# A change to a kernel

A Trainium2 kernel in Tile for eight cores. Each change is traced through the code before it is run; then its result is given, and at the end why.

## The inputs

From the reference program:

~~~python
D_MODEL = 1024
BATCH = 1
SEQ = 256
DEPTH = 1
CHUNK = 64
N_MEM = 256
A_HEADS = 8
A_HEAD_DIM = 64
KV_RANK = 128
IDX_HEADS = 8
IDX_DIM = 32
TOPK_MAX = 256
Q_BLOCK = 128
CONV_CH = 512
CONV_WIDTH = 31
C_HEADS = 4
C_HEAD_DIM = 128
N_BRANCH = 3
N_EXPERTS = 32
TOP_K = 4
D_EXPERT = 1024
SWIGLU_LIMIT = 7.0
SWIGLU_ALPHA = 1.702
MOE_BLOCK = 256
LN_EPS = 1e-5
NEG_INF = -1e30
A_SCALE = A_HEAD_DIM ** -0.5
IDX_SCALE = (IDX_HEADS * IDX_DIM) ** -0.5
C_SCALE = C_HEAD_DIM ** -0.5
DN_ALPHA = (2 * DEPTH) ** 0.25
DN_BETA = (8 * DEPTH) ** -0.25
SPLITS = (A_HEADS * A_HEAD_DIM, KV_RANK, IDX_HEADS * IDX_DIM, IDX_DIM, IDX_HEADS,
          2 * CONV_CH, C_HEADS * C_HEAD_DIM, N_BRANCH * D_MODEL)
D_IN = sum(SPLITS)
kernel_name = 'hybrid_dsa_conformer_memory_moe_deepnorm'
_first_inputs = setup_float32
~~~

The reference program's inputs, by name, type and shape, before any split over the cores:

~~~text
x: bfloat16 [1, 256, 1024]
mem: bfloat16 [1, 256, 1024]
ln0_g: bfloat16 [1024]
ln0_b: bfloat16 [1024]
w_in: bfloat16 [1, 1024, 5544]
b_in: bfloat16 [1, 5544]
kv_norm_g: bfloat16 [1, 128]
w_uk: bfloat16 [1, 8, 128, 64]
w_uv: bfloat16 [1, 8, 128, 64]
w_o_a: bfloat16 [1, 512, 1024]
w_dw: bfloat16 [1, 31, 512]
b_dw: bfloat16 [1, 512]
conv_ln_g: bfloat16 [1, 512]
conv_ln_b: bfloat16 [1, 512]
w_pw2: bfloat16 [1, 512, 1024]
b_pw2: bfloat16 [1, 1024]
w_mem_k: bfloat16 [1, 1024, 512]
w_mem_v: bfloat16 [1, 1024, 512]
w_o_c: bfloat16 [1, 512, 1024]
w_out: bfloat16 [1, 1024, 1024]
b_out: bfloat16 [1, 1024]
ln1_g: bfloat16 [1, 1024]
ln1_b: bfloat16 [1, 1024]
w_router: bfloat16 [1, 1024, 32]
b_router: bfloat16 [1, 32]
w1: bfloat16 [1, 32, 1024, 2048]
b1: bfloat16 [1, 32, 2048]
w2: bfloat16 [1, 32, 1024, 1024]
b2: bfloat16 [1, 32, 1024]
ln2_g: bfloat16 [1, 1024]
ln2_b: bfloat16 [1, 1024]
~~~

## The kernel

This version passes the check below.

~~~python
import numpy as np
import ml_dtypes
import concourse.bass as bass
from concourse import mybir
C8 = ("core_a", "core_b", "hbm")
BF = mybir.dt.bfloat16
F32 = mybir.dt.float32
ALU = mybir.AluOpType
ACTF = mybir.ActivationFunctionType
AX = mybir.AxisListType
RG = [list(range(8))]
NB = 2.0 ** 0.25
EPS = 1e-5
A_SCALE = 64 ** -0.5
C_SCALE = 128 ** -0.5
BIG = 1e30
NE, NL = 4, 4
DEPTH = 1 << 20
O_QA, O_CKV, O_QI, O_KI, O_WI, O_GLU, O_QC, O_GATE = 0, 512, 640, 896, 928, 936, 1960, 2472
def input_shard_spec():
    return {
        "x": (None, C8, None),
        "w_uk": (None, C8, None, None),
        "w_o_a": (None, None, C8),
        "w_pw2": (None, None, C8),
        "b_pw2": (None, C8),
        "w_dw": (None, None, C8),
        "b_dw": (None, C8),
        "w_mem_k": (None, None, C8),
        "w_mem_v": (None, None, C8),
        "w_o_c": (None, None, C8),
        "w_out": (None, C8, None),
        "w1": (None, C8, None, None),
        "b1": (None, C8, None),
        "w2": (None, C8, None, None),
        "b2": (None, C8, None),
    }
def _const_bf16():
    p = np.arange(128)
    ident = np.eye(128)
    sel = (p[:, None] % 32 == p[None, :] % 32) * 1.0
    lt = (p[:, None] < p[None, :]) * 1.0
    s64 = (p[:, None] % 64 == np.arange(64)[None, :]) * 1.0
    rq = np.zeros((128, 2, 32))
    for a in range(2):
        rq[p, a, 16 * a + p % 16] = 1.0
    hm = (p[:, None] // 32 == np.arange(4)[None, :]) * 1.0
    t = np.concatenate([ident, sel, lt, s64, rq.reshape(128, 64), hm], axis=1)
    return t.astype(ml_dtypes.bfloat16)
def _core_f32():
    p = np.arange(128)
    m = p % 32
    t = np.zeros((8, 128, 4), np.float32)
    for c in range(8):
        q = 32 * c + m
        t[c, :, 0] = -q
        t[c, :, 1] = 64 * (q // 64) + 63
        for g in range(2):
            h = 4 * g + p // 32
            t[c, :, 2 + g] = -(2.0 ** -(h + 1.0))
    return t
class _InOrder:
    def __init__(self, tc, eng):
        self._tc, self._eng, self.held = tc, eng, True
    def __getattr__(self, name):
        f = getattr(self._eng, name)
        if not callable(f):
            return f
        def call(*a, **k):
            r = f(*a, **k)
            if self.held and hasattr(r, "ins"):
                self._tc.keep_in_program_order(r)
            return r
        return call
def kernel(tc, ins, outs):
    nc = tc.nc
    V, S, T = (_InOrder(tc, e) for e in (nc.vector, nc.scalar, nc.tensor))
    G, SY = nc.gpsimd, nc.sync
    out = outs[0]
    pid = SY.partition_id()
    pidv = nc.vector.partition_id()
    P_ = tc.sbuf_pool(name="pers", bufs=1)
    P = P_.__enter__()
    WE_ = tc.sbuf_pool(name="wearly", bufs=NE)
    WE = WE_.__enter__()
    F_ = tc.sbuf_pool(name="front", bufs=1)
    F = F_.__enter__()
    PS_ = tc.psum_pool(name="psf", bufs=8)
    PS = PS_.__enter__()
    def ps(p=128, n=512, dt=F32):
        return PS.tile([p, n], dt, name="ps")
    ctab = nc.inline_tensor(_const_bf16(), name="ctab")
    qtab = nc.inline_tensor(_core_f32(), name="qtab")
    b_in = ins["b_in"]
    wv = ins["w_in"][0].rearrange("(k p) n -> p k n", p=128)
    sent = []
    def ld(out_, in_, kb):
        d = SY.dma_start(out=out_, in_=in_)
        tc.keep_in_program_order(d)
        sent.append((d, kb * 1024))
        tot, j = 0, len(sent) - 1
        while j >= 0 and tot + sent[j][1] <= DEPTH:
            tot += sent[j][1]
            j -= 1
        if j >= 0:
            tc.add_manual_dep(d.ins, sent[j][0].ins.name,
                              mybir.DependencyInfo(mybir.DependencyClass.Sync, mybir.DependencyReason.DATA),
                              reason="loads in flight")
        return d
    xo = F.tile([128, 256], BF, name="xo")
    ld(xo[:], ins["x"][0].rearrange("m (g f) -> g m f", g=4), 64)
    ct = P.tile([128, 516], BF, name="ct")
    S.dma_start(out=ct[:], in_=ctab[:, :])
    ident, sel, lt = (ct[:, 128 * i:128 * i + 128] for i in range(3))
    s64 = ct[:, 384:448]
    rq = ct[:, 448:512].rearrange("p (a m) -> p a m", a=2)
    hm = ct[:, 512:516]
    tvb = P.tile([128, 7, 256], BF, name="tvb")
    def ldb(i, v):
        ld(tvb[:, i], v.rearrange("(g f) -> g f", g=4).unsqueeze(1).broadcast_to([4, 32, 256]), 64)
    ldb(0, ins["ln0_g"])
    ldb(1, ins["ln0_b"])
    wik = F.tile([128, 8, 424], BF, name="wik")
    for j in range(2):
        ld(wik[:, 4 * j:4 * j + 4], wv[:, 4 * j:4 * j + 4, O_CKV:O_CKV + 424], 424)
    bik = F.tile([1, 424], BF, name="bik")
    ld(bik[:], b_in[:, O_CKV:O_CKV + 424], 1)
    gvb = F.tile([32, 128], BF, name="gvb")
    ld(gvb[:], ins["kv_norm_g"][0].unsqueeze(0).broadcast_to([32, 128]), 8)
    qt = P.tile([128, 4], F32, name="qt")
    ld(qt[:], qtab[bass.ds(pid, 1), :, :].rearrange("o p c -> p (o c)"), 2)
    mem = F.tile([128, 2, 1024], BF, name="mem", tag="mem_s")
    ld(mem[:], ins["mem"][0].rearrange("(a p) d -> p a d", p=128), 512)
    wmk = F.tile([128, 8, 64], BF, name="wmk")
    ld(wmk[:], ins["w_mem_k"][0].rearrange("(k p) n -> p k n", p=128), 256)
    wmv = F.tile([128, 8, 64], BF, name="wmv")
    ld(wmv[:], ins["w_mem_v"][0].rearrange("(k p) n -> p k n", p=128), 256)
    wqa = F.tile([128, 8, 64], BF, name="wqa")
    ld(wqa[:], wv[:, :, bass.ds(pid * 64 + O_QA, 64)], 256)
    wqc = F.tile([128, 8, 64], BF, name="wqc")
    ld(wqc[:], wv[:, :, bass.ds(pid * 64 + O_QC, 64)], 256)
    wuk = F.tile([128, 64], BF, name="wuk")
    ld(wuk[:], ins["w_uk"][0, 0], 32)
    vr = F.tile([32, 128], BF, name="vr")
    nc.vector.memset(vr[:], 0.0)
    ld(vr[0:1, 0:64], b_in[:, bass.ds(pid * 64 + O_QA, 64)], 1)
    ld(vr[1:4, 0:64], b_in[0, O_GLU:O_GLU + 1536].rearrange("(r n) -> r n", r=3)[:, bass.ds(pid * 64, 64)], 1)
    wgg = F.tile([128, 8, 64], BF, name="wgg")
    ld(wgg[:], wv[:, :, bass.ds(pid * 64 + O_GLU + 512, 64)], 256)
    wga = F.tile([128, 8, 64], BF, name="wga")
    ld(wga[:], wv[:, :, bass.ds(pid * 64 + O_GLU, 64)], 256)
    wdr = F.tile([16, 128], BF, name="wdr")
    nc.vector.memset(wdr[:], 0.0)
    ld(wdr[0:15], ins["w_dw"][0, 0:30].rearrange("(i d) f -> i d f", d=2), 4)
    ld(wdr[15:16, 0:64], ins["w_dw"][0, 30:31], 1)
    ld(vr[4:5, 0:64], ins["b_dw"][:, :], 1)
    ld(vr[5:13, 0:64], ins["conv_ln_g"][0].rearrange("(k p) -> k p", p=64), 1)
    ld(vr[13:21, 0:64], ins["conv_ln_b"][0].rearrange("(k p) -> k p", p=64), 1)
    ld(vr[21:22, :], ins["b_pw2"][:, :], 1)
    ld(vr[22:25, :], b_in[0, O_GATE:].rearrange("(i n) -> i n", i=3)[:, bass.ds(pid * 128, 128)], 1)
    wgt = F.tile([128, 8, 3, 128], BF, name="wgt")
    for i in range(3):
        ld(wgt[:, :, i], wv[:, :, bass.ds(pid * 128 + O_GATE + 1024 * i, 128)], 512)
    wuv = F.tile([128, 8, 64], BF, name="wuv")
    ld(wuv[:], ins["w_uv"][0].rearrange("h r d -> r h d"), 256)
    wpb = F.tile([64, 8, 128], BF, name="wpw")
    ld(wpb[:], ins["w_pw2"][0].rearrange("(k p) n -> p k n", p=64), 256)
    wob, wcb = (F.tile([128, 4, 128], BF, name=n) for n in ("woa", "woc"))
    for t_, n in ((wcb, "w_o_c"), (wob, "w_o_a")):
        ld(t_[:], ins[n][0].rearrange("(k p) n -> p k n", p=128), 256)
    ldb(2, ins["b_out"][0])
    ldb(3, ins["ln1_g"][0])
    ldb(4, ins["ln1_b"][0])
    wout = F.tile([128, 1024], BF, name="wout")
    ld(wout[:], ins["w_out"][0], 256)
    wrt = F.tile([128, 8, 32], BF, name="wrt")
    ld(wrt[:], ins["w_router"][0].rearrange("(k p) n -> p k n", p=128), 128)
    brr = F.tile([1, 32], BF, name="brr")
    ld(brr[:], ins["b_router"][:, :], 1)
    b1r = P.tile([16, 4, 128], BF, name="b1r")
    ld(b1r[:], ins["b1"][0].rearrange("e (j f) -> j e f", j=16), 16)
    b2r = P.tile([4, 1024], BF, name="b2r")
    ld(b2r[:], ins["b2"][0], 8)
    ldb(5, ins["ln2_g"][0])
    ldb(6, ins["ln2_b"][0])
    w1v = [ins["w1"][0, e].rearrange("(k p) (t n) -> p k t n", p=128, t=2) for e in range(4)]
    w2v = [ins["w2"][0, e].rearrange("(k p) n -> p k n", p=128) for e in range(4)]
    def load_unit(pool, e, u):
        if u < 2:
            t = pool.tile([128, 8, 2, 512], BF, name="wu")
            for j in range(4):
                for h_ in range(2):
                    ld(t[:, 2 * j:2 * j + 2, h_], w1v[e][:, 2 * j:2 * j + 2, h_, 512 * u:512 * u + 512], 256)
        else:
            t = pool.tile([128, 8, 1024], BF, name="wu")
            for j in range(8):
                ld(t[:, j], w2v[e][:, j], 256)
        return t
    units = {}
    for i in range(NE):
        units[divmod(i, 3)] = load_unit(WE, *divmod(i, 3))
    hT = F.tile([128, 8, 256], BF, name="hT")
    kA = F.tile([128, 256], F32, name="kA")
    ckT = F.tile([128, 256], BF, name="ckT")
    qlr = F.tile([128, 8, 32], BF, name="qlr")
    qcr = F.tile([64, 8, 32], BF, name="qcr")
    kTr = F.tile([64, 8, 256], BF, name="kTr")
    vr_ = F.tile([128, 2, 8, 64], BF, name="vr_")
    cvr = F.tile([64, 8, 32], BF, name="cvr")
    cuA = F.tile([64, 8, 8, 2, 16], BF, name="cuA")
    ocA = F.tile([128, 8, 4, 2, 16], BF, name="ocA")
    oaA = F.tile([128, 8, 4, 2, 16], BF, name="oaA")
    orec = F.tile([128, 2, 1024], BF, name="orec")
    h1A = P.tile([128, 2, 1024], BF, name="h1A")
    gA = P.tile([128, 2, 32], F32, name="gA")
    rec = P.tile([128, 2, 1024], BF, name="rec")
    bufs_ = [t[:] for t in (hT, kA, ckT, qlr, qcr, kTr, vr_, cvr, cuA, ocA, oaA, orec, h1A, gA)]
    cm_ = tc.collective(replica_groups=RG, shared_outs=bufs_, sems=12)
    cc = cm_.__enter__()
    nx = [0]
    def exchange(items, form="repeat"):
        s_ = cc.sems[nx[0]]
        nx[0] += 1
        inc = 0
        for dst, src, pattern, kw in items:
            inc += cc.remote_dma_broadcast_einops(dst, src, remote_sem=s_, **{form: pattern}, **kw)
        cc.wait_inc(s_, inc, acquire=[i[0] for i in items])
    mh = P.tile([128, 1], F32, name="mh")
    nc.vector.memset(mh[:], -0.5)
    onesb = P.tile([128, 128], BF, name="onesb")
    nc.vector.memset(onesb[:], 1.0)
    ones32 = P.tile([128, 128], F32, name="ones32")
    nc.vector.memset(ones32[:], 1.0)
    epsr = P.tile([1, 4], F32, name="epsr")
    nc.vector.memset(epsr[:], 0.0)
    nc.vector.memset(epsr[:, 1:2], EPS)
    z1 = F.tile([1, 128], BF, name="z1")
    nc.vector.memset(z1[:], 1.0)
    up = F.tile([128, 288], BF, name="up")
    nc.vector.memset(up[:], 0.0)
    iof = P.tile([128, 256], F32, name="iof")
    G.iota(iof[:], pattern=[[1, 256]], base=0, channel_multiplier=0, allow_small_or_imprecise_dtypes=True)
    selm = P.tile([128, 2, 128], F32, name="selm")
    V.tensor_scalar(out=selm[:, 0], in0=sel, scalar1=1.0 / 1024, scalar2=None, op0=ALU.mult)
    V.tensor_scalar(out=selm[:, 1], in0=sel, scalar1=-1.0 / 1024, scalar2=None, op0=ALU.mult)
    sel32 = F.tile([128, 128], F32, name="sel32")
    S.copy(sel32[:], sel)
    def ln_mid(src, ss, gi, u, pool, nm):
        pm = pool()
        T.matmul(pm[:, 0:3], lhsT=ones32[0:1], rhs=epsr[:, 0:3], start=True, stop=False, skip_group_check=True)
        V.tensor_tensor(out=u[:], in0=src[:], in1=tvb[:, gi], op=ALU.mult)
        T.matmul(pm[:, 0:2], lhsT=selm[:, 0], rhs=ss[:], start=False, stop=True, skip_group_check=True)
        T.matmul(pm[:, 2:3], lhsT=selm[:, 1], rhs=ss[:, 0:1], start=False, stop=True, skip_group_check=True)
        mm = P.tile([128, 3], F32, name=nm + "mm")
        V.tensor_copy(mm[:], pm[:, 0:3])
        r = P.tile([128, 1], F32, name=nm + "r")
        V.scalar_tensor_tensor(out=r[:], in0=mm[:, 0:1], scalar=mm[:, 2:3], in1=mm[:, 1:2], op0=ALU.mult, op1=ALU.add)
        G.tensor_tensor(out=r[:], in0=r[:], in1=mh[:], op=ALU.pow)
        V.scalar_tensor_tensor(out=u[:], in0=tvb[:, gi], scalar=mm[:, 2:3], in1=u[:], op0=ALU.mult, op1=ALU.add)
        return r
    h0 = F.tile([128, 256], F32, name="h0")
    t0_ = F.tile([128, 256], F32, name="t0_")
    sq = F.tile([128, 256], F32, name="sq")
    s0 = F.tile([128, 2], F32, name="s0")
    V.tensor_reduce(out=s0[:, 0:1], in_=xo[:], axis=AX.X, op=ALU.add)
    S.activation(out=sq[:], in_=xo[:], func=ACTF.Square, accum_out=s0[:, 1:2])
    r0 = ln_mid(xo, s0, 0, t0_, ps, "l0")
    wkr = F.tile([128, 8, 4, 32], BF, name="wkr")
    V.tensor_copy(wkr[:], wik[:, :, 384:416].unsqueeze(2).broadcast_to([128, 8, 4, 32]))
    bkr = F.tile([1, 4, 32], BF, name="bkr")
    V.tensor_copy(bkr[:], bik[:, 384:416].unsqueeze(1).broadcast_to([1, 4, 32]))
    hi = F.tile([128, 2, 256], BF, name="hi")
    V.scalar_tensor_tensor(out=hi[:, 0], in0=t0_[:], scalar=r0[:], in1=tvb[:, 1], op0=ALU.mult, op1=ALU.add)
    pt = ps(128, 512, BF)
    for b in range(2):
        T.transpose(pt[:, 128 * b:128 * b + 128], hi[:, 0, 128 * b:128 * b + 128], ident)
    V.scalar_tensor_tensor(out=h0[:], in0=t0_[:], scalar=r0[:], in1=tvb[:, 1], op0=ALU.mult, op1=ALU.add)
    hO = F.tile([128, 2, 8, 32], BF, name="hO")
    S.copy(hO[:, 0].rearrange("p k m -> p (k m)"), pt[:, 0:256])
    kb = [2 * (j % 4) + j // 4 for j in range(8)]
    exchange([(hT[:, 4 * i:4 * i + 4].rearrange("p k (r m) -> p k r m", r=8), hO[:, 0, 4 * i:4 * i + 4], "R p k m -> S p k R m", {})
              for i in range(2)])
    V.tensor_tensor(out=hi[:, 1], in0=h0[:], in1=hi[:, 0], op=ALU.subtract)
    pt2 = ps(128, 512, BF)
    for b in range(2):
        T.transpose(pt2[:, 128 * b:128 * b + 128], hi[:, 1, 128 * b:128 * b + 128], ident)
    S.copy(hO[:, 1].rearrange("p k m -> p (k m)"), pt2[:, 0:256])
    pk = ps()
    T.matmul(pk[:, 0:32], lhsT=bkr[:].rearrange("p r d -> p (r d)"), rhs=z1[:, 0:32], start=True, stop=False)
    for l in range(2):
        for j in range(8):
            T.matmul(pk[:, 0:32], lhsT=wkr[:, kb[j]].rearrange("p r d -> p (r d)"), rhs=hO[:, l, j],
                     start=False, stop=(l == 1 and j == 7))
    kO = F.tile([128, 32], F32, name="kO")
    V.tensor_copy(kO[:], pk[:, 0:32])
    exchange([(kA[:].rearrange("p (r m) -> p r m", r=8), kO[:], "R p m -> S p R m", {})])
    pcO = ps()
    T.matmul(pcO[0:32, 0:128], lhsT=z1[0:1, 0:32], rhs=bik[:, 0:128], start=True, stop=False)
    for j in range(8):
        T.matmul(pcO[0:32, 0:128], lhsT=hO[:, 0, j], rhs=wik[:, kb[j], 0:128], start=False, stop=(j == 7))
    css = F.tile([32, 2], F32, name="css")
    csq = F.tile([32, 128], F32, name="csq")
    S.activation(out=csq[:], in_=pcO[0:32, 0:128], func=ACTF.Square, accum_out=css[:, 0:1])
    qbd = F.tile([128, 2, 4, 32], F32, name="qbd")
    for g in range(2):
        pq = ps()
        T.matmul(pq[:, 0:32], lhsT=bik[:, 128 + 128 * g:256 + 128 * g], rhs=z1[:, 0:32], start=True, stop=False)
        for l in range(2):
            for j in range(8):
                T.matmul(pq[:, 0:32], lhsT=wik[:, kb[j], 128 + 128 * g:256 + 128 * g], rhs=hO[:, l, j],
                         start=False, stop=(l == 1 and j == 7))
        V.tensor_tensor(out=qbd[:, g], in0=pq[:, 0:32].unsqueeze(1).broadcast_to([128, 4, 32]),
                        in1=hm.unsqueeze(2).broadcast_to([128, 4, 32]), op=ALU.mult)
        if g == 0:
            V.tensor_scalar(out=css[:, 1:2], in0=css[:, 0:1], scalar1=1.0 / 128, scalar2=EPS, op0=ALU.mult, op1=ALU.add)
            G.tensor_tensor(out=css[:, 1:2], in0=css[:, 1:2], in1=mh[0:32], op=ALU.pow)
    pwx = ps()
    T.matmul(pwx[0:32, 0:8], lhsT=z1[:, 0:32], rhs=bik[:, 416:424], start=True, stop=False)
    for l in range(2):
        for j in range(8):
            T.matmul(pwx[0:32, 0:8], lhsT=hO[:, l, j], rhs=wik[:, kb[j], 416:424], start=False, stop=(l == 1 and j == 7))
    w32 = F.tile([32, 8], F32, name="w32")
    V.tensor_copy(w32[:], pwx[0:32, 0:8])
    pwr = ps()
    T.matmul(pwr[:, 0:8], lhsT=sel32[0:32], rhs=w32[:], start=True, stop=True)
    cO = F.tile([32, 128], BF, name="cO")
    V.scalar_tensor_tensor(out=cO[:], in0=pcO[0:32, 0:128], scalar=css[:, 1:2], in1=gvb[:], op0=ALU.mult, op1=ALU.mult)
    wx = F.tile([128, 2, 4], F32, name="wx")
    V.tensor_tensor(out=wx[:], in0=pwr[:, 0:8].rearrange("p (g h) -> p g h", g=2), in1=hm.unsqueeze(1).broadcast_to([128, 2, 4]), op=ALU.mult)
    wcol = F.tile([128, 2], F32, name="wcol")
    V.tensor_reduce(out=wcol[:], in_=wx[:], axis=AX.X, op=ALU.add)
    pcT = ps(128, 32, BF)
    T.transpose(pcT[:, 0:32], cO[:], ident[0:32, 0:32])
    cOT = F.tile([128, 32], BF, name="cOT")
    S.copy(cOT[:], pcT[:, 0:32])
    exchange([(ckT[:].rearrange("p (r m) -> p r m", r=8), cOT[:], "R p m -> S p R m", {})])
    adm = F.tile([128, 256], F32, name="adm", tag="adm_s")
    V.tensor_scalar(out=adm[:], in0=iof[:], scalar1=qt[:, 1:2], scalar2=-BIG, op0=ALU.is_gt, op1=ALU.mult)
    memT = F.tile([128, 8, 256], BF, name="memT", tag="memT_s")
    for k2 in range(2):
        pm_ = ps(128, 1024, BF)
        for k in range(4):
            for a in range(2):
                T.transpose(pm_[:, 256 * k + 128 * a:256 * k + 128 * a + 128], mem[:, a, 512 * k2 + 128 * k:512 * k2 + 128 * k + 128], ident)
        S.copy(memT[:, 4 * k2:4 * k2 + 4].rearrange("p k n -> p (k n)"), pm_[:])
    pmk = ps()
    for k in range(8):
        T.matmul(pmk[0:64, 0:256], lhsT=wmk[:, k], rhs=memT[:, k], start=(k == 0), stop=(k == 7))
    pmv = ps()
    for a in range(2):
        for k in range(8):
            T.matmul(pmv[:, 64 * a:64 * a + 64], lhsT=memT[:, k, 128 * a:128 * a + 128], rhs=wmv[:, k], start=(k == 0), stop=(k == 7))
    kvs = F.tile([64, 256], BF, name="kvs")
    S.activation(out=kvs[:], in_=pmk[0:64, 0:256], func=ACTF.Identity, scale=C_SCALE)
    vvs = F.tile([128, 2, 64], BF, name="vvs")
    S.copy(vvs[:].rearrange("p a d -> p (a d)"), pmv[:, 0:128])
    pu = ps(64, 128, BF)
    T.transpose(pu[0:64, 0:128], wuk[:], ident)
    wukT = F.tile([64, 128], BF, name="wukT")
    S.copy(wukT[:], pu[0:64, 0:128])
    exchange([(kTr[:], kvs[:], "R p f -> S p R f", {}),
              (vr_[:], vvs[:], "R p a d -> S p a R d", {})])
    rel = F.tile([128, 2, 256], F32, name="rel")
    psc = ps()
    for g in range(2):
        pg = ps()
        T.matmul(pg[:, 0:256], lhsT=qbd[:, g].rearrange("p h m -> p (h m)"), rhs=kA[:], start=True, stop=True)
        V.tensor_scalar(out=rel[:, g], in0=pg[:, 0:256], scalar1=0.0, scalar2=wcol[:, g:g + 1], op0=ALU.max, op1=ALU.mult)
    pv = ps(128, 64, BF)
    T.transpose(pv[:, 0:32], vr[:], ident[0:32, 0:32])
    T.transpose(pv[:, 32:48], wdr[:], ident[0:16, 0:16])
    vc = F.tile([128, 48], F32, name="vc")
    S.copy(vc[:], pv[:, 0:48])
    vch = F.tile([128, 4], F32, name="vch")
    S.activation(out=vch[:, 0:3], in_=vc[:, 22:25], func=ACTF.Copy, scale=0.5)
    S.activation(out=vch[:, 3:4], in_=vc[:, 2:3], func=ACTF.Copy, scale=0.5)
    for g in range(2):
        T.matmul(psc[:, 0:256], lhsT=sel32[:], rhs=rel[:, g], start=(g == 0), stop=(g == 1))
    sc = F.tile([128, 256], F32, name="sc", tag="sc_s")
    V.tensor_tensor(out=sc[:], in0=psc[:, 0:256], in1=adm[:], op=ALU.add)
    wk1 = F.tile([128, 256], F32, name="wk1", tag="wk1_s")
    cur = [sc]
    def top8():
        m8 = F.tile([128, 8], F32, name="m8", bufs=2)
        V.max(out=m8[:], in_=cur[0][:])
        V.match_replace(out=wk1[:], in_to_replace=m8[:], in_values=cur[0][:], imm_value=-3.0e38)
        cur[0] = wk1
    top8()
    pa = ps()
    for j in range(8):
        T.matmul(pa[0:64, 0:256], lhsT=wqa[:, kb[j]], rhs=hT[:, j], start=(j == 0), stop=(j == 7))
    qa = F.tile([64, 256], BF, name="qa")
    S.activation(out=qa[:], in_=pa[0:64, 0:256], func=ACTF.Identity, bias=vc[0:64, 0:1], scale=1.0)
    pc = ps()
    for j in range(8):
        T.matmul(pc[0:64, 0:256], lhsT=wqc[:, kb[j]], rhs=hT[:, j], start=(j == 0), stop=(j == 7))
    pl = ps()
    T.matmul(pl[:, 0:256], lhsT=wukT[:], rhs=qa[:], start=True, stop=True)
    qcs = F.tile([64, 256], BF, name="qcs")
    S.activation(out=qcs[:], in_=pc[0:64, 0:256], func=ACTF.Identity, bias=vc[0:64, 3:4], scale=1.0)
    qls = F.tile([128, 256], BF, name="qls")
    S.activation(out=qls[:], in_=pl[:, 0:256], func=ACTF.Identity, scale=A_SCALE)
    exchange([(qcr[:], qcs[:], "R p (S m) -> S p R m", {}), (qlr[:], qls[:], "R p (S m) -> S p R m", {})], "rearrange")
    top8()
    wdg = F.tile([128, 16, 64], BF, name="wdg")
    G.tensor_tensor(out=wdg[:], in0=s64.unsqueeze(1).broadcast_to([128, 16, 64]),
                    in1=vc[:, 32:48].unsqueeze(2).broadcast_to([128, 16, 64]), op=ALU.mult)
    pga, pgg = ps(), ps()
    for pg_, w_ in ((pgg, wgg), (pga, wga)):
        for j in range(8):
            T.matmul(pg_[0:64, 0:256], lhsT=w_[:, kb[j]], rhs=hT[:, j], start=(j == 0), stop=(j == 7))
    gt = F.tile([64, 256], F32, name="gt")
    S.activation(out=gt[:], in_=pgg[0:64, 0:256], func=ACTF.Tanh, bias=vch[0:64, 3:4], scale=0.5)
    ga = F.tile([64, 256], F32, name="ga")
    S.activation(out=ga[:], in_=pga[0:64, 0:256], func=ACTF.Identity, bias=vc[0:64, 1:2], scale=1.0)
    V.scalar_tensor_tensor(out=up[0:64, 30:286], in0=gt[:], scalar=1.0, in1=ga[:], op0=ALU.add, op1=ALU.mult)
    V.scalar_tensor_tensor(out=up[64:128, 29:285], in0=gt[:], scalar=1.0, in1=ga[:], op0=ALU.add, op1=ALU.mult)
    top8()
    pcv = ps()
    for i in range(16):
        T.matmul(pcv[0:64, 0:256], lhsT=wdg[:, i], rhs=up[:, 2 * i:2 * i + 256], start=(i == 0), stop=(i == 15))
    cvs = F.tile([64, 256], BF, name="cvs")
    S.activation(out=cvs[:], in_=pcv[0:64, 0:256], func=ACTF.Identity, bias=vc[0:64, 4:5], scale=0.5)
    exchange([(cvr[:], cvs[:], "R p (S m) -> S p R m", {})], "rearrange")
    top8()
    pcl = ps()
    for h in range(4):
        for b in range(2):
            T.matmul(pcl[32 * h:32 * h + 32, 0:256], lhsT=qcr[:, 2 * h + b], rhs=kTr[:, 2 * h + b],
                     start=(b == 0), stop=(b == 1))
    cm = F.tile([128, 4], F32, name="cm")
    V.tensor_reduce(out=cm[:, 0:1], in_=pcl[:, 0:256], axis=AX.X, op=ALU.max, negate=True)
    pCf = F.tile([128, 256], F32, name="pCf")
    S.activation(out=pCf[:], in_=pcl[:, 0:256], func=ACTF.Exp, bias=cm[:, 0:1], scale=1.0, accum_out=cm[:, 2:3])
    pcn = ps(128, 256, BF)
    for b in range(2):
        T.transpose(pcn[:, 128 * b:128 * b + 128], ckT[:, 128 * b:128 * b + 128], ident)
    ckN = F.tile([128, 2, 128], BF, name="ckN")
    S.copy(ckN[:].rearrange("p b n -> p (b n)"), pcn[:])
    dist = F.tile([128, 256], F32, name="dist")
    S.activation(out=dist[:], in_=iof[:], func=ACTF.Abs, bias=qt[:, 0:1], scale=1.0)
    sd = F.tile([128, 2, 256], BF, name="sd")
    for g in range(2):
        S.activation(out=sd[:, g], in_=dist[:], func=ACTF.Identity, scale=qt[:, 2 + g:3 + g])
    top8()
    V.reciprocal(cm[:, 3:4], cm[:, 2:3])
    pC = F.tile([128, 256], BF, name="pC")
    V.tensor_scalar(out=pC[:], in0=pCf[:], scalar1=cm[:, 3:4], scalar2=None, op0=ALU.mult)
    pct = ps(128, 256, BF)
    for b in range(2):
        T.transpose(pct[:, 128 * b:128 * b + 128], pC[:, 128 * b:128 * b + 128], ident)
    pCT = F.tile([128, 2, 128], BF, name="pCT")
    S.copy(pCT[:].rearrange("p b n -> p (b n)"), pct[:, 0:256])
    pco = ps()
    for h in range(4):
        for b in range(2):
            T.matmul(pco[:, 32 * h:32 * h + 32], lhsT=vr_[:, b, 2 * h:2 * h + 2, :].rearrange("p r d -> p (r d)"),
                     rhs=pCT[:, b, 32 * h:32 * h + 32], start=(b == 0), stop=(b == 1))
    ocT = F.tile([128, 4, 32], BF, name="ocT")
    S.copy(ocT[:].rearrange("p b m -> p (b m)"), pco[:, 0:128])
    exchange([(ocA[:].rearrange("p r b a q -> p r (b a q)"), ocT[:].rearrange("p b m -> p (b m)"), "R p f -> S p R f", {})])
    top8()
    cvf = cvr[:]
    cq = F.tile([64, 8, 32], F32, name="cq")
    S.activation(out=cq[:], in_=cvf, func=ACTF.Square)
    pst = ps()
    for R in range(8):
        T.matmul(pst[0:32, 0:1], lhsT=cvf[:, R], rhs=onesb[0:64, 0:1], start=(R == 0), stop=(R == 7))
    for R in range(8):
        T.matmul(pst[0:32, 1:2], lhsT=cq[:, R], rhs=ones32[0:64, 0:1], start=(R == 0), stop=(R == 7))
    cst = F.tile([32, 4], F32, name="cst")
    V.tensor_scalar(out=cst[:, 0:2], in0=pst[0:32, 0:2], scalar1=1.0 / 512, scalar2=None, op0=ALU.mult)
    V.scalar_tensor_tensor(out=cst[:, 2:3], in0=cst[:, 0:1], scalar=cst[:, 0:1], in1=cst[:, 1:2], op0=ALU.mult, op1=ALU.subtract)
    V.tensor_scalar(out=cst[:, 2:3], in0=cst[:, 2:3], scalar1=-1.0, scalar2=EPS, op0=ALU.mult, op1=ALU.add)
    cst2 = F.tile([32, 1], F32, name="cst2")
    G.tensor_tensor(out=cst2[:], in0=cst[:, 2:3], in1=mh[0:32], op=ALU.pow)
    dg = F.tile([32, 64], F32, name="dg")
    S.activation(out=dg[:, 0:32], in_=ident[0:32, 0:32], func=ACTF.Identity, scale=cst[:, 0:1])
    S.activation(out=dg[:, 32:64], in_=ident[0:32, 0:32], func=ACTF.Identity, scale=cst2[:])
    pbc = ps()
    T.matmul(pbc[0:64, 0:64], lhsT=ones32[0:32, 0:64], rhs=dg[:], start=True, stop=True)
    cbc = F.tile([64, 64], F32, name="cbc")
    S.copy(cbc[:], pbc[0:64, 0:64])
    cn = F.tile([64, 8, 32], F32, name="cn")
    b8 = lambda ap: ap.unsqueeze(1).broadcast_to([64, 8, 32])
    b32 = lambda ap: ap.unsqueeze(2).broadcast_to([64, 8, 32])
    G.tensor_tensor(out=cn[:], in0=cvf, in1=b8(cbc[:, 0:32]), op=ALU.subtract)
    G.tensor_tensor(out=cn[:], in0=cn[:], in1=b8(cbc[:, 32:64]), op=ALU.mult)
    G.tensor_tensor(out=cn[:], in0=cn[:], in1=b32(vc[0:64, 5:13]), op=ALU.mult)
    G.tensor_tensor(out=cn[:], in0=cn[:], in1=b32(vc[0:64, 13:21]), op=ALU.add)
    ctt = F.tile([64, 8, 32], F32, name="ctt")
    S.activation(out=ctt[:], in_=cn[:], func=ACTF.Tanh, scale=0.5)
    o3 = lambda p_: p_[:, 0:256].rearrange("p (a r q) -> p a r q", a=2, r=8)
    gts = F.tile([128, 3, 256], F32, name="gts")
    for i in range(3):
        pgt = ps()
        for j in range(8):
            T.matmul(o3(pgt), lhsT=wgt[:, kb[j], i], rhs=hT[:, j].rearrange("p (r a q) -> p a r q", r=8, a=2), start=(j == 0), stop=(j == 7))
        S.activation(out=gts[:, i], in_=pgt[:, 0:256], func=ACTF.Tanh, bias=vch[:, i:i + 1], scale=0.5)
    top8()
    top8()
    wr32 = F.tile([128, 8, 32], F32, name="wr32")
    S.copy(wr32[:], wrt[:])
    br32 = F.tile([1, 32], F32, name="br32")
    S.copy(br32[:], brr[:])
    ident32 = F.tile([128, 128], F32, name="ident32")
    S.copy(ident32[:], ident)
    lgp = [ps(), ps()]
    for g in range(2):
        T.matmul(lgp[g][:, 0:256], lhsT=qlr[:, 4 * g:4 * g + 4].rearrange("p h m -> p (h m)"), rhs=ckT[:],
                 start=True, stop=False, skip_group_check=True)
        T.matmul(lgp[g][:, 0:256], lhsT=ident, rhs=sd[:, g], start=False, stop=False, skip_group_check=True)
    mb = F.tile([128, 256], BF, name="mb")
    V.tensor_scalar(out=mb[:], in0=wk1[:], scalar1=-2.0e38, scalar2=-BIG, op0=ALU.is_gt, op1=ALU.mult)
    cu = F.tile([64, 8, 32], BF, name="cu")
    V.scalar_tensor_tensor(out=cu[:], in0=ctt[:], scalar=1.0, in1=cn[:], op0=ALU.add, op1=ALU.mult)
    exchange([(cuA[:].rearrange("p r b a q -> p r (b a q)"), cu[:].rearrange("p b m -> p (b m)"), "R p f -> S p R f", {})])
    for g in range(2):
        T.matmul(lgp[g][:, 0:256], lhsT=ident, rhs=mb[:], start=False, stop=True, skip_group_check=True)
    l0 = F.tile([128, 2, 256], F32, name="l0")
    pA = F.tile([128, 2, 256], BF, name="pA")
    sm = F.tile([128, 6], F32, name="sm")
    for g in range(2):
        V.tensor_reduce(out=sm[:, g:g + 1], in_=lgp[g][:, 0:256], axis=AX.X, op=ALU.max, negate=True)
        S.activation(out=l0[:, g], in_=lgp[g][:, 0:256], func=ACTF.Exp, bias=sm[:, g:g + 1], scale=1.0, accum_out=sm[:, 2 + g:3 + g])
    pT = ps(128, 512, BF)
    for g in range(2):
        V.reciprocal(sm[:, 4 + g:5 + g], sm[:, 2 + g:3 + g])
        V.tensor_scalar(out=pA[:, g], in0=l0[:, g], scalar1=sm[:, 4 + g:5 + g], scalar2=None, op0=ALU.mult)
        for b in range(2):
            T.transpose(pT[:, 256 * b + 128 * g:256 * b + 128 * g + 128], pA[:, g, 128 * b:128 * b + 128], ident)
    pTs = F.tile([128, 2, 256], BF, name="pTs")
    S.copy(pTs[:, 0], pT[:, 0:256])
    V.tensor_copy(pTs[:, 1], pT[:, 256:512])
    po = ps()
    for b in range(2):
        T.matmul(po[:, 0:256], lhsT=ckN[:, b], rhs=pTs[:, b], start=(b == 0), stop=(b == 1))
    olT = F.tile([128, 8, 32], BF, name="olT")
    V.tensor_copy(olT[:].rearrange("p h m -> p (h m)"), po[:, 0:256])
    pe0, pe1 = ps(), ps()
    for h in range(8):
        o_ = 64 * (h % 2)
        T.matmul((pe0, pe1)[h % 2][o_:o_ + 64, 32 * (h // 2):32 * (h // 2) + 32], lhsT=wuv[:, h], rhs=olT[:, h], start=True, stop=True)
    oaT = F.tile([128, 4, 32], BF, name="oaT")
    V.tensor_copy(oaT[0:64].rearrange("p b m -> p (b m)"), pe0[0:64, 0:128])
    S.copy(oaT[64:128].rearrange("p b m -> p (b m)"), pe1[64:128, 0:128])
    exchange([(oaA[:].rearrange("p r b a q -> p r (b a q)"), oaT[:].rearrange("p b m -> p (b m)"), "R p f -> S p R f", {})])
    nat = lambda t, b: t[:, :, b].rearrange("p r a q -> p a r q")
    pyb, pyc, pya = ps(), ps(), ps()
    for b in range(4):
        T.matmul(o3(pyc), lhsT=wcb[:, b], rhs=nat(ocA, b), start=(b == 0), stop=(b == 3))
    for b in range(8):
        T.matmul(o3(pyb), lhsT=wpb[:, b], rhs=nat(cuA, b), start=(b == 0), stop=(b == 7))
    yb = F.tile([128, 256], F32, name="yb")
    S.activation(out=yb[:], in_=pyb[:, 0:256], func=ACTF.Identity, bias=vc[:, 21:22], scale=0.5)
    mx = F.tile([128, 256], F32, name="mx", tag="adm_s")
    my = F.tile([128, 256], F32, name="my", tag="sc_s")
    V.scalar_tensor_tensor(out=my[:], in0=gts[:, 2], scalar=1.0, in1=pyc[:, 0:256], op0=ALU.add, op1=ALU.mult)
    V.scalar_tensor_tensor(out=mx[:], in0=gts[:, 1], scalar=1.0, in1=yb[:], op0=ALU.add, op1=ALU.mult)
    V.tensor_tensor(out=mx[:], in0=mx[:], in1=my[:], op=ALU.add)
    V.scalar_tensor_tensor(out=t0_[:], in0=h0[:], scalar=NB, in1=tvb[:, 2], op0=ALU.mult, op1=ALU.add)
    for b in range(4):
        T.matmul(o3(pya), lhsT=wob[:, b], rhs=nat(oaA, b), start=(b == 0), stop=(b == 3))
    mz = F.tile([128, 256], F32, name="mz", tag="wk1_s")
    V.scalar_tensor_tensor(out=mz[:], in0=gts[:, 0], scalar=1.0, in1=pya[:, 0:256], op0=ALU.add, op1=ALU.mult)
    mxb = F.tile([128, 256], BF, name="mxb")
    V.tensor_tensor(out=mxb[:], in0=mz[:], in1=mx[:], op=ALU.add)
    opar = F.tile([128, 2, 1024], BF, name="opar", tag="mem_s")
    for a in range(2):
        for n in range(2):
            pw = ps()
            T.matmul(pw[:], lhsT=mxb[:, 128 * a:128 * a + 128], rhs=wout[:, 512 * n:512 * n + 512], start=True, stop=True)
            if n:
                V.tensor_scalar(out=opar[:, a, 512 * n:512 * n + 512], in0=pw[:], scalar1=0.5, scalar2=None, op0=ALU.mult)
            else:
                S.activation(out=opar[:, a, 512 * n:512 * n + 512], in_=pw[:], func=ACTF.Identity, scale=0.5)
    exchange([(orec[:], opar[:], "R (S q) a f -> S (R q) a f", {})], "rearrange")
    def sum8(dst, rec_):
        for a in range(2):
            for g in range(4):
                T.matmul(dst[32 * g:32 * g + 32, 0:256], lhsT=rq[:, a], rhs=rec_[:, a, 256 * g:256 * g + 256], start=(a == 0), stop=(a == 1))
    pso = ps()
    sum8(pso, orec)
    pre1 = F.tile([128, 256], F32, name="pre1")
    s1 = F.tile([128, 2], F32, name="s1")
    V.scalar_tensor_tensor(out=pre1[:], in0=pso[:, 0:256], scalar=1.0, in1=t0_[:], op0=ALU.mult, op1=ALU.add, accum_out=s1[:, 0:1])
    S.activation(out=sq[:], in_=pre1[:], func=ACTF.Square, accum_out=s1[:, 1:2])
    u1 = F.tile([128, 256], F32, name="u1")
    r1 = ln_mid(pre1, s1, 3, u1, ps, "l1")
    h1 = P.tile([128, 256], F32, name="h1")
    h1b = P.tile([128, 256], BF, name="h1b")
    V.scalar_tensor_tensor(out=h1[:], in0=u1[:], scalar=r1[:], in1=tvb[:, 4], op0=ALU.mult, op1=ALU.add)
    S.copy(h1b[:], h1[:])
    exchange([(h1A[:, :, 256 * g:256 * g + 256], h1b[32 * g:32 * g + 32], "R (a q) f -> S (R q) a f", dict(sizes={"a": 2}))
              for g in range(4)])
    pht = ps()
    for b in range(2):
        T.transpose(pht[:, 128 * b:128 * b + 128], h1[:, 128 * b:128 * b + 128], ident32[:])
    h1T = F.tile([128, 2, 4, 32], F32, name="h1T")
    V.tensor_copy(h1T[:].rearrange("p b g m -> p (b g m)"), pht[:, 0:256])
    plg = ps()
    T.matmul(plg[0:32, 0:32], lhsT=ones32[0:1, 0:32], rhs=br32[:], start=True, stop=False)
    for k in range(8):
        g, b = divmod(k, 2)
        T.matmul(plg[0:32, 0:32], lhsT=h1T[:, b, g], rhs=wr32[:, k], start=False, stop=(k == 7))
    lgt = F.tile([32, 32], F32, name="lgt")
    V.tensor_copy(lgt[:], plg[0:32, 0:32])
    t8 = F.tile([32, 8], F32, name="t8")
    V.max(out=t8[:], in_=lgt[:])
    r2 = F.tile([32, 4], F32, name="r2")
    V.tensor_scalar(out=r2[:, 0:1], in0=t8[:, 0:1], scalar1=-1.0, scalar2=None, op0=ALU.mult)
    ex = F.tile([32, 32], F32, name="ex")
    S.activation(out=ex[:], in_=lgt[:], func=ACTF.Exp, bias=r2[:, 0:1], scale=1.0)
    gm = F.tile([32, 32], F32, name="gm")
    V.scalar_tensor_tensor(out=gm[:], in0=lgt[:], scalar=t8[:, 3:4], in1=ex[:], op0=ALU.is_ge, op1=ALU.mult, accum_out=r2[:, 1:2])
    V.reciprocal(r2[:, 2:3], r2[:, 1:2])
    gg = F.tile([32, 32], F32, name="gg")
    V.tensor_scalar(out=gg[:], in0=gm[:], scalar1=r2[:, 2:3], scalar2=None, op0=ALU.mult)
    exchange([(gA[:], gg[:], "R (a q) f -> S (R q) a f", dict(sizes={"a": 2}))])
    cm_.__exit__(None, None, None)
    e16 = P.tile([16, 16, 64], BF, name="e16")
    S.copy(e16[:], ct[0:16, 0:16].unsqueeze(2).broadcast_to([16, 16, 64]))
    go = P.tile([128, 2, 4], F32, name="go")
    V.tensor_copy(go[:], gA[:, :, bass.ds(pidv * 4, 4)])
    mo = P.tile([128, 2, 4], BF, name="mo")
    V.tensor_scalar(out=mo[:], in0=go[:], scalar1=0.0, scalar2=None, op0=ALU.is_gt)
    gob = P.tile([128, 2, 4], BF, name="gob")
    S.copy(gob[:], go[:])
    pp = ps()
    T.matmul(pp[:, 0:4], lhsT=lt, rhs=mo[:, 0], start=True, stop=True)
    T.matmul(pp[:, 4:8], lhsT=lt, rhs=mo[:, 1], start=True, stop=False)
    T.matmul(pp[:, 4:8], lhsT=onesb[:], rhs=mo[:, 0], start=False, stop=True)
    pos = P.tile([128, 2, 4], F32, name="pos")
    V.tensor_scalar(out=pos[:], in0=mo[:], scalar1=-1000.0, scalar2=1000.0, op0=ALU.mult, op1=ALU.add)
    V.tensor_tensor(out=pos[:].rearrange("p a e -> p (a e)"), in0=pos[:].rearrange("p a e -> p (a e)"), in1=pp[:, 0:8], op=ALU.add)
    pcnt = ps()
    for a in range(2):
        T.matmul(pcnt[0:1, 0:4], lhsT=onesb[:, 0:1], rhs=mo[:, a], start=(a == 0), stop=(a == 1))
    pgt_ = ps(128, 256, BF)
    for a in range(2):
        T.transpose(pgt_[0:4, 128 * a:128 * a + 128], gob[:, a], ident)
    goT = P.tile([4, 2, 128], BF, name="goT")
    S.copy(goT[:].rearrange("p a t -> p (a t)"), pgt_[0:4, 0:256])
    cnt = P.tile([1, 3, 4], mybir.dt.int32, name="cnt")
    V.tensor_copy(cnt[:, 0], pcnt[0:1, 0:4])
    for i in range(2):
        V.tensor_scalar(out=cnt[:, 1 + i], in0=pcnt[0:1, 0:4], scalar1=64.0 + 64 * i, scalar2=None, op0=ALU.is_gt)
    PS_.__exit__(None, None, None)
    F_.__exit__(None, None, None)
    V.held = S.held = T.held = False
    WL_ = tc.sbuf_pool(name="wlate", bufs=NL, reuse_waits="tile")
    WL = WL_.__enter__()
    M_ = tc.sbuf_pool(name="moe", bufs=2, reuse_waits="tile")
    M = M_.__enter__()
    PM_ = tc.psum_pool(name="psm", bufs=1, reuse_waits="tile")
    PM = PM_.__enter__()
    for i in range(NE, 12):
        units[divmod(i, 3)] = load_unit(WL if i < NE + NL else WE, *divmod(i, 3))
    def psm():
        return PM.tile([128, 512], F32, name="hp", bufs=4)
    acc = [[PM.tile([128, 512], F32, name=f"acc{a}{n}") for n in range(2)] for a in range(2)]
    for a in range(2):
        for n in range(2):
            T.matmul(acc[a][n][:], lhsT=goT[:, a], rhs=b2r[:, 512 * n:512 * n + 512], start=True, stop=False, skip_group_check=True)
    def gather(e, s0_):
        SS = M.tile([128, 2, 64], BF, name="SS")
        SG = M.tile([128, 2, 2, 64], BF, name="SG")
        for a in range(2):
            V.tensor_scalar(out=SS[:, a], in0=iof[:, s0_:s0_ + 64], scalar1=pos[:, a, e:e + 1], scalar2=None, op0=ALU.is_equal)
        px = psm()
        for k in range(8):
            for a in range(2):
                T.matmul(px[:, 64 * k:64 * k + 64], lhsT=h1A[:, a, 128 * k:128 * k + 128], rhs=SS[:, a], start=(a == 0), stop=(a == 1))
        xg = M.tile([128, 8, 64], BF, name="xg")
        S.copy(xg[:].rearrange("p k c -> p (k c)"), px[:])
        for a in range(2):
            for d in range(2):
                V.tensor_scalar(out=SG[:, a, d], in0=iof[:, s0_:s0_ + 64], scalar1=pos[:, a, e:e + 1], scalar2=go[:, a, e:e + 1],
                                op0=ALU.is_equal, op1=ALU.mult)
        sgp = PM.tile([128, 256], BF, name="hp", bufs=4)
        for a in range(2):
            T.transpose(sgp[:, 128 * a:128 * a + 128], SG[:, a].rearrange("p d c -> p (d c)"), ident)
        sgT = M.tile([128, 256], BF, name="sgT")
        V.tensor_scalar(out=sgT[:], in0=sgp[:], scalar1=0.5, scalar2=None, op0=ALU.mult)
        return xg, sgT
    def up_half(e, u, xg, act):
        w = units[(e, u)]
        pgu = psm()
        for t_ in range(2):
            T.matmul(pgu[:, 256 * t_:256 * t_ + 256], lhsT=b1r[:, e], rhs=e16[:, 8 * t_ + 4 * u:8 * t_ + 4 * u + 4].rearrange("p j c -> p (j c)"),
                     start=(t_ == 0), stop=False, skip_group_check=True)
        for t_ in range(2):
            for f in range(4):
                o_ = pgu[:, 256 * t_ + 64 * f:256 * t_ + 64 * f + 64]
                for k in range(8):
                    T.matmul(o_, lhsT=w[:, k, t_, 128 * f:128 * f + 128], rhs=xg[:, k], start=False, stop=(k == 7), skip_group_check=True)
        g7 = M.tile([128, 256], F32, name="g7")
        V.tensor_scalar(out=g7[:], in0=pgu[:, 0:256], scalar1=7.0, scalar2=None, op0=ALU.min)
        th = M.tile([128, 256], F32, name="th")
        S.activation(out=th[:], in_=g7[:], func=ACTF.Tanh, scale=0.851)
        u7 = M.tile([128, 256], F32, name="u7")
        V.tensor_scalar(out=u7[:], in0=pgu[:, 256:512], scalar1=7.0, scalar2=-7.0, op0=ALU.min, op1=ALU.max)
        V.scalar_tensor_tensor(out=g7[:], in0=th[:], scalar=1.0, in1=g7[:], op0=ALU.add, op1=ALU.mult)
        V.scalar_tensor_tensor(out=act[:, 4 * u:4 * u + 4].rearrange("p f c -> p (f c)"), in0=u7[:], scalar=1.0, in1=g7[:],
                               op0=ALU.add, op1=ALU.mult)
    def down(e, act, sgT):
        w = units[(e, 2)]
        Y = M.tile([128, 1024], BF, name="Y")
        for n in range(2):
            py = psm()
            for f in range(0, 8, 2):
                for d in range(2):
                    T.matmul(py[64 * d:64 * d + 64], lhsT=act[:, f + d], rhs=w[:, f + d, 512 * n:512 * n + 512], start=(f == 0), stop=(f == 6))
            (V.tensor_copy if n else S.copy)(Y[:, 512 * n:512 * n + 512], py[:])
            for a in range(2):
                T.matmul(acc[a][n][:], lhsT=sgT[:, 128 * a:128 * a + 128], rhs=Y[:, 512 * n:512 * n + 512], start=False,
                         stop=False, skip_group_check=True)
    def chunk(e, s0_):
        xg, sgT = gather(e, s0_)
        act = M.tile([128, 8, 64], BF, name="act")
        up_half(e, 0, xg, act)
        up_half(e, 1, xg, act)
        down(e, act, sgT)
    ET = mybir.EngineType
    EN = [ET.PE, ET.Activation, ET.DVE]
    for e in range(4):
        more = [nc.values_load(cnt[0:1, 1 + i, e:e + 1], engines=EN, min_val=0, max_val=1) for i in range(2)]
        for i in range(2):
            tc.mark_branch_hint_location(f"more{e}{i}", more[i], EN)
        chunk(e, 0)
        with tc.If(more[0] > 0, label=f"more{e}0"):
            chunk(e, 64)
        with tc.If(more[1] > 0, label=f"more{e}1"):
            chunk(e, 128)
            chunk(e, 192)
    zz = M.tile([1, 128], BF, name="zz", bufs=1)
    V.memset(zz[:], 0.0)
    for a in range(2):
        for n in range(2):
            T.matmul(acc[a][n][:], lhsT=zz[:], rhs=b2r[0:1, 512 * n:512 * n + 512], start=False, stop=True, skip_group_check=True)
    part = M.tile([128, 2, 1024], BF, name="part", tag="pr", bufs=2)
    for a in range(2):
        for n in range(2):
            (V.tensor_copy if n else S.copy)(part[:, a, 512 * n:512 * n + 512], acc[a][n][:])
    with tc.collective(replica_groups=RG, shared_outs=[rec[:]], sems=1) as c2_:
        c2_.wait_inc(c2_.sems[0], c2_.remote_dma_broadcast_einops(rec[:], part[:], remote_sem=c2_.sems[0],
                                                                  rearrange="R (S q) a f -> S (R q) a f"), acquire=[rec[:]])
    pf = psm()
    sum8(pf, rec)
    pre2 = M.tile([128, 256], F32, name="pre2", bufs=1)
    s2 = M.tile([128, 2], F32, name="s2", bufs=1)
    sq2 = M.tile([128, 256], F32, name="sq2", bufs=1)
    u2 = M.tile([128, 256], F32, name="u2", bufs=1)
    V.scalar_tensor_tensor(out=pre2[:], in0=h1[:], scalar=NB, in1=pf[:, 0:256], op0=ALU.mult, op1=ALU.add, accum_out=s2[:, 0:1])
    S.activation(out=sq2[:], in_=pre2[:], func=ACTF.Square, accum_out=s2[:, 1:2])
    rr2 = ln_mid(pre2, s2, 5, u2, psm, "l2")
    fo = M.tile([128, 256], BF, name="fo", bufs=1)
    V.scalar_tensor_tensor(out=fo[:], in0=u2[:], scalar=rr2[:], in1=tvb[:, 6], op0=ALU.mult, op1=ALU.add)
    fA = P.tile([128, 2, 1024], BF, name="fA")
    with tc.collective(replica_groups=RG, shared_outs=[fA[:]], sems=1) as c3_:
        inc = 0
        for g in range(4):
            inc += c3_.remote_dma_broadcast_einops(fA[:, :, 256 * g:256 * g + 256], fo[32 * g:32 * g + 32], remote_sem=c3_.sems[0],
                                                   repeat="R (a q) f -> S (R q) a f", sizes={"a": 2})
        c3_.wait_inc(c3_.sems[0], inc, acquire=[fA[:]])
    ov = out[0].rearrange("(r a q) f -> a r q f", r=8, a=2)
    for a in range(2):
        (SY, S)[a].dma_start(out=ov[a], in_=fA[:, a])
    for p_ in (PM_, M_, WL_, WE_, P_):
        p_.__exit__(None, None, None)
~~~

## The check

Each version is built for the chip and then run in the instruction-level simulator with its race detector on. The run must end, and the outputs must be finite and agree with the reference within bounds. A version can fail by a data race, a semaphore race, a deadlock, NaN or inf, wrong values, a read of memory that it has not written, or a refusal by the build. The simulator fills memory that was never written with NaN and refuses most reads of bytes that still belong to an earlier tile. Tile gives a tile its slot at its first write; tiles of one tag take their slots in the order in which the code first writes them, while other ready work may be reordered; a deadlock over slots is found when the kernel is built.

## Change 1, to the kernel above

~~~diff
--- before.py
+++ after.py
@@ -663,24 +663,23 @@
         for n in range(2):
             T.matmul(acc[a][n][:], lhsT=goT[:, a], rhs=b2r[:, 512 * n:512 * n + 512], start=True, stop=False, skip_group_check=True)
     def gather(e, s0_):
-        SS = M.tile([128, 2, 64], BF, name="SS")
-        SG = M.tile([128, 2, 2, 64], BF, name="SG")
+        SS = M.tile([128, 2, 64], BF, name="SS", bufs=3)
+        SG = M.tile([128, 2, 2, 64], BF, name="SG", bufs=3)
         for a in range(2):
             V.tensor_scalar(out=SS[:, a], in0=iof[:, s0_:s0_ + 64], scalar1=pos[:, a, e:e + 1], scalar2=None, op0=ALU.is_equal)
         px = psm()
         for k in range(8):
             for a in range(2):
                 T.matmul(px[:, 64 * k:64 * k + 64], lhsT=h1A[:, a, 128 * k:128 * k + 128], rhs=SS[:, a], start=(a == 0), stop=(a == 1))
-        xg = M.tile([128, 8, 64], BF, name="xg")
+        xg = M.tile([128, 8, 64], BF, name="xg", bufs=3)
         S.copy(xg[:].rearrange("p k c -> p (k c)"), px[:])
         for a in range(2):
-            for d in range(2):
-                V.tensor_scalar(out=SG[:, a, d], in0=iof[:, s0_:s0_ + 64], scalar1=pos[:, a, e:e + 1], scalar2=go[:, a, e:e + 1],
-                                op0=ALU.is_equal, op1=ALU.mult)
+            V.tensor_scalar(out=SG[:, a], in0=iof[:, s0_:s0_ + 64].unsqueeze(1).broadcast_to([128, 2, 64]), scalar1=pos[:, a, e:e + 1],
+                            scalar2=go[:, a, e:e + 1], op0=ALU.is_equal, op1=ALU.mult)
         sgp = PM.tile([128, 256], BF, name="hp", bufs=4)
         for a in range(2):
             T.transpose(sgp[:, 128 * a:128 * a + 128], SG[:, a].rearrange("p d c -> p (d c)"), ident)
-        sgT = M.tile([128, 256], BF, name="sgT")
+        sgT = M.tile([128, 256], BF, name="sgT", bufs=3)
         V.tensor_scalar(out=sgT[:], in0=sgp[:], scalar1=0.5, scalar2=None, op0=ALU.mult)
         return xg, sgT
     def up_half(e, u, xg, act):
@@ -723,16 +722,23 @@
         down(e, act, sgT)
     ET = mybir.EngineType
     EN = [ET.PE, ET.Activation, ET.DVE]
+    more = [[nc.values_load(cnt[0:1, 1 + i, e:e + 1], engines=EN, min_val=0, max_val=1) for i in range(2)] for e in range(4)]
+    nxt = gather(0, 0)
     for e in range(4):
-        more = [nc.values_load(cnt[0:1, 1 + i, e:e + 1], engines=EN, min_val=0, max_val=1) for i in range(2)]
-        for i in range(2):
-            tc.mark_branch_hint_location(f"more{e}{i}", more[i], EN)
-        chunk(e, 0)
-        with tc.If(more[0] > 0, label=f"more{e}0"):
+        tc.mark_branch_hint_location(f"more{e}0", more[e][0], EN)
+        xg, sgT = nxt
+        act = M.tile([128, 8, 64], BF, name="act")
+        up_half(e, 0, xg, act)
+        up_half(e, 1, xg, act)
+        if e < 3:
+            nxt = gather(e + 1, 0)
+        down(e, act, sgT)
+        with tc.If(more[e][0] > 0, label=f"more{e}0"):
+            tc.mark_branch_hint_location(f"more{e}1", more[e][1], EN)
             chunk(e, 64)
-        with tc.If(more[1] > 0, label=f"more{e}1"):
-            chunk(e, 128)
-            chunk(e, 192)
+            with tc.If(more[e][1] > 0, label=f"more{e}1"):
+                chunk(e, 128)
+                chunk(e, 192)
     zz = M.tile([1, 128], BF, name="zz", bufs=1)
     V.memset(zz[:], 0.0)
     for a in range(2):
~~~

### Trace

1. Hunks in order.
- `gather`: `SS`, `SG`, `xg` and `sgT` in pool `moe` go from the pool's 2 slots to `bufs=3`. The two writes per `a` into `SG[:, a, d]` become one write of `SG[:, a]` from a broadcast `iof`.
- Main loop: the eight `values_load` calls move in front of the loop. `gather(0, 0)` runs first, and `gather(e + 1, 0)` sits between `up_half(e, 1, ...)` and `down(e, ...)`.
- Conditionals: the test on `more[e][1]` moves inside the block of `more[e][0]`, with its hint.
- PSUM: the `hp` tag (4 banks) is used in a new order; `acc` is not altered. No semaphore is written by hand.

2. New operand of `V.tensor_scalar`. `iof[:, s0_:s0_ + 64]` is [128, 64] F32; `unsqueeze(1).broadcast_to([128, 2, 64])` gives steps 0 and 1 along the partition. The output `SG[:, a]` of the [128, 2, 2, 64] tile is [128, 2, 64]. The shapes match, dim 0 is still the partition, and one tensor input plus two F32 pointer scalars fits VectorE. Both d halves get `(iof == pos) * go`, as the two old instructions gave. `T.transpose` reads all 128 columns of `SG[:, a]`, every one written. The operand is legal.

3. Space. The additions per partition are `SS` 256, `SG` 512, `xg` 1024 and `sgT` 512 bytes: 2304 bytes. Weight units are 16384 bytes each, eight slots: 128 KiB. The `pers` pool comes to around 27 KiB and `moe` to around 31 KiB with the growth. That is near 186 KiB, against about 208 KiB usable by the Trainium skill's SBUF page, so the margin exceeds 15 KiB.

4. Is the data handed over correctly? For e = 0, `nxt` holds (xg, sgT) of expert 0, slot 0 to 63. `xg, sgT = nxt` binds them, both `up_half` calls read that `xg`, `nxt` is rebound to expert 1, and `down(0, act, sgT)` still reads the old `sgT`. At e = 2 `gather(3, 0)` runs; at e = 3 the guard `if e < 3` skips it and `nxt` from e = 2 is used. No expert is dropped or doubled. `pos`, `go` and `h1A` are all written before the loop.

5. Slots of `xg`, by hand. First writes in code order: g(0,0), g(1,0), then in the blocks g(0,64), g(0,128), g(0,192), then g(2,0).
- g(0,0) takes one slot, g(1,0) a second; g(1,0) is read only after the conditionals.
- g(0,64) takes the third. g(0,0)'s last reader is `up_half(0, 1, ...)`, before the block, so its slot is free for g(0,128).
- g(0,192): under strict rotation it would want g(1,0)'s slot, whose readers lie after the block, and that would be a cycle. Does the allocation rotate?

6. Tile's scheduler takes slots from a free pool, with a release per tile that depends on its accessors. So g(0,192) takes the slot of g(0,64), whose readers ended inside the outer block ahead of the inner one. At most the live g(e+1,0) and two working tiles are needed, which is exactly three. At e = 1, g(2,0) comes while g(1,0) is live; the other two slots have been released. `sgT` goes the same way: g(0,0)'s is last read in `down(0)`, ahead of the block. The cycle suspected in step 5 does not form.

7. `SS` and `SG` are finished inside their own `gather`, so nothing of them lives across a block. `act` keeps 2 slots: the e-level tile ends in `down` before the blocks, and chunk tiles alternate. `g7`, `th`, `u7` and `Y` are unchanged in lifetime.

8. PSUM `hp`, four banks, around e = 0: px, sgp, pgu, pgu, px, sgp, py, py. Each is evacuated by its own `S.copy` or `V` line, and none waits on a tile that comes later. `acc` takes 4 banks, so 8 are in use. Can `gather`'s `start=True` clear bits of an open group? By the Trainium skill's PSUM page a first matmul clears its own bank and quadrants; `px` owns its bank while `pgu`, `py` and `acc` hold others. Each 64-column group in `px` is closed before the next starts. That closes the bank question.

9. Nested conditional. `cnt[:, 1 + i]` is count > 64 and count > 128, so the second implies the first; nesting runs chunks 128 and 192 in exactly the same cases. Instructions in the blocks are on TensorE, ScalarE and VectorE, which are `EN`; the predicates are loaded on all three. Weight DMAs stay outside: `load_unit` for i = 4 to 11 stands before the loop.

10. Weight slots: units 8 to 11 reuse those of units 0 to 3, (0,0), (0,1), (0,2) and (1,0). Their last readers are now in e's outer or nested block, still before anything that needs units 8 to 11: unit 8 is (2,2), read at e = 2. `gather(e + 1, 0)` reads no weight, so the prefetch adds no edge back to a load. No cycle there.

11. Registers and hints. Eight values on each of three engines are live from the front instead of two at a time. The printed lines do not show the register count; eight scalar values are modest. The inner hint sits in the outer block, in front of its test, and is skipped together with it when the block is not taken.

12. Weighing. The riskiest new access is `nxt`'s `xg` and `sgT`, kept over up to three `gather` calls inside conditionals; `bufs=3` with free-pool slots closes it. The remaining doubts are the builder's treatment of tiles live across nested blocks and the longer register lives. No line leads to a failure, so the forecast is a pass.

Verdict before the run: it passes the check (chance of passing: 83 in 100).

### Result

The version deadlocked.

~~~text
concourse.bass_interp.DeadlockException: Deadlock detected!
Tile xg_1345 (needed by I-1320, BassTileConditionalBlock from kernel.py::736) is waiting for a slot of tag 'xg' (without tag= or offset=, a tile's tag is its name) of pool 'moe' (bufs=3); only 1 of that tag's slots is held (by xg_1286), but this control-flow block can't start until as many are free as its body uses.
Tile wu_941 (needed by I-942, InstDMACopy from kernel.py::98) is waiting for a slot of tag 'wu' (without tag= or offset=, a tile's tag is its name) of pool 'wearly' (bufs=4); all of that tag's slots are held by wu_182, wu_191, wu_200, wu_209.
If the tiles on a line above must be live at the same time, raise bufs= for their tag or give some of them another tag.
Core 0, ins I-943, InstDMACopy from kernel.py::98 deadlocked waiting for instruction I-942, InstDMACopy from kernel.py::98 to start in instruction I-943
Core 0, ins I-944, InstDMACopy from kernel.py::98 deadlocked waiting for instruction I-943, InstDMACopy from kernel.py::98 to start in instruction I-944
Core 0, ins I-949, InstDMACopy from kernel.py::98 deadlocked waiting for instruction I-945, InstDMACopy from kernels/tile_own_1d9b98433c1
~~~

## Trying a fix

The message says that the conditional block needing `xg_1345` cannot start: of the 3 slots of `xg`, one is held by `xg_1286`, and as many must be free as the body uses. After `gather(e + 1, 0)`, the held tile is likely that prefetch's `xg`, read only after the block. The outer body now holds `chunk(e, 64)`, `chunk(e, 128)` and `chunk(e, 192)`: three `xg` tiles, so 3 + 1 exceeds 3. Step 6 counted slots one by one, not for the block as a unit. Nesting together with the prefetch set this off. `wu_941` likely waits only because units read in the block are unreleased. With one tag for these `xg` tiles, a repair must supply four slots while keeping nesting and prefetch. `sgT` has the same lifetimes and count, so it needs four too; `SS` and `SG` end inside each gather.

~~~diff
--- before.py
+++ after.py
@@ -672,5 +672,5 @@
             for a in range(2):
                 T.matmul(px[:, 64 * k:64 * k + 64], lhsT=h1A[:, a, 128 * k:128 * k + 128], rhs=SS[:, a], start=(a == 0), stop=(a == 1))
-        xg = M.tile([128, 8, 64], BF, name="xg", bufs=3)
+        xg = M.tile([128, 8, 64], BF, name="xg", bufs=4)
         S.copy(xg[:].rearrange("p k c -> p (k c)"), px[:])
         for a in range(2):
@@ -680,5 +680,5 @@
         for a in range(2):
             T.transpose(sgp[:, 128 * a:128 * a + 128], SG[:, a].rearrange("p d c -> p (d c)"), ident)
-        sgT = M.tile([128, 256], BF, name="sgT", bufs=3)
+        sgT = M.tile([128, 256], BF, name="sgT", bufs=4)
         V.tensor_scalar(out=sgT[:], in0=sgp[:], scalar1=0.5, scalar2=None, op0=ALU.mult)
         return xg, sgT
~~~

With four slots, the prefetched tile holds one and three remain for the three chunks of the outer body, for `xg` and `sgT` alike. The cost is 1024 + 512 bytes per partition, well inside the margin of step 3. `act`, `hp`, `SS` and `SG` have no tile live across the block. The remaining risks are the nested hint and eight loaded values per engine, which the deadlock may have hidden. A pass is likely. Chance of passing: 84 in 100.

The patched version passed the check.

The run confirms that four slots for `xg` and `sgT` let the outer block start, and that the `wu` wait went with it; the patched version was not run on a chip. The patch cures the fault and keeps the prefetch and the nesting, for 1536 more bytes per partition. The two lines ran together, so the need for `sgT`'s fourth slot is not proven alone. No other tag whose tiles are first written in a block has a tile live across that block.

## Why change 1 failed

The rule is in the message: a control-flow block "can't start until as many are free as its body uses". Tile schedules an If block as a discrete unit, so a tile that is read only after the block keeps its slot out of the block's reach. Before the change nothing was prefetched, and a block used at most two `xg` tiles on two slots.

On a chip. The build stops while the instructions are being ordered, so no program exists and nothing reaches a chip.

The trace in hindsight. Step 6 went wrong: "So g(0,192) takes the slot of g(0,64) ... At most the live g(e+1,0) and two working tiles are needed, which is exactly three." It assumed that a block claims slots tile by tile as its body proceeds.

Step 5 had found the right tag, tiles and holder, but asked only whether allocation rotates. The question it left out was how many slots must be free at the block's entry.

The nesting raised that number from two to three. Step 9 checked which chunks run, the engines and the weight loads, but not the slots. Step 6's "`sgT` goes the same way" carries the same error over, and step 12 closed the riskiest access on it. Step 7's account of `act` holds: three chunk tiles on two slots pass, because no `act` tile is live across the block.

The trace named no second fault, and the patched version showed none.

To carry over. When a change keeps a tile live across a Tile `If` or nests blocks, add for each tag the slots held at entry by tiles that the body does not use to the slots the whole body uses, inner blocks included, and compare the sum with `bufs`. The body of a block cannot use more than `bufs` slots of a tag, so a body with at least as many tiles of the tag as slots cannot start while a tile that it does not use holds one of them, whatever it releases inside.
